# A change to a kernel

A Trainium2 kernel in Tile for eight cores. Each change is traced through the code before it is run; then its result is given, and at the end why.

## The inputs

From the reference program:

~~~python
D_MODEL = 1024
BATCH = 1
SEQ = 2048
DEPTH = 2
CTX_LEN = 256
GRID_W = 64
Q_BLOCK = 128
ROPE_THETA = 10000.0
EPS = 1e-6
MLA_HEADS = 6
MLA_Q_RANK = 256
MLA_KV_RANK = 128
MLA_NOPE = 64
MLA_ROPE = 32
MLA_V = 64
MLA_WIDTH = MLA_HEADS * MLA_V
GQA_HEADS = 6
GQA_KV_HEADS = 2
GQA_HEAD_DIM = 64
GQA_WIDTH = GQA_HEADS * GQA_HEAD_DIM
CONV_CH = 256
CONV_K = 31
MIX_WIDTH = MLA_WIDTH + GQA_WIDTH + CONV_CH
L_MLA_KV = 0
L_MLA_KR = L_MLA_KV + MLA_KV_RANK
L_GQA_K = L_MLA_KR + MLA_ROPE
L_GQA_V = L_GQA_K + GQA_KV_HEADS * GQA_HEAD_DIM
KV_COLS = L_GQA_V + GQA_KV_HEADS * GQA_HEAD_DIM
OFF_MLA_Q = 0
OFF_KV = OFF_MLA_Q + MLA_Q_RANK
OFF_GQA_Q = OFF_KV + KV_COLS
OFF_CONV = OFF_GQA_Q + GQA_WIDTH
OFF_GATE = OFF_CONV + 2 * CONV_CH
IN_COLS = OFF_GATE + MIX_WIDTH
kernel_name = "hybrid_mla_gqa_conformer_dit"
_drawn_inputs = setup_float32
def setup_float32(seed: int = 0) -> dict:
    key = jax.random.key(0)
    ks = jax.random.split(key, 24)
    f32 = jnp.float32
    nrm = lambda k, shape, s: jax.random.normal(k, shape, f32) * s
    L, D = DEPTH, D_MODEL
    return {
        'x': nrm(ks[0], (BATCH, SEQ, D), 1.0),
        'c': nrm(ks[1], (BATCH, D), 1.0),
        'ctx': nrm(ks[2], (BATCH, CTX_LEN, D), 1.0),
        'c_ctx': nrm(ks[3], (D,), 1.0),
        'norm_w': 1.0 + nrm(ks[4], (L, D), 0.05),
        'w_mod': nrm(ks[5], (L, D, 3 * D), 0.5 * D ** -0.5),
        'b_mod': nrm(ks[6], (L, 3 * D), 0.02),
        'w_in': nrm(ks[7], (L, D, IN_COLS), D ** -0.5),
        'mla_q_norm': 1.0 + nrm(ks[8], (L, MLA_Q_RANK), 0.05),
        'mla_w_uq': nrm(ks[9], (L, MLA_Q_RANK, MLA_HEADS * (MLA_NOPE + MLA_ROPE)), MLA_Q_RANK ** -0.5),
        'mla_kv_norm': 1.0 + nrm(ks[10], (L, MLA_KV_RANK), 0.05),
        'mla_w_ukv': nrm(ks[11], (L, MLA_KV_RANK, MLA_HEADS * (MLA_NOPE + MLA_V)), MLA_KV_RANK ** -0.5),
        'gqa_q_norm': 1.0 + nrm(ks[12], (L, GQA_HEAD_DIM), 0.05),
        'gqa_k_norm': 1.0 + nrm(ks[13], (L, GQA_HEAD_DIM), 0.05),
        'conv_dw_w': nrm(ks[14], (L, CONV_K, CONV_CH), CONV_K ** -0.5),
        'conv_dw_b': nrm(ks[15], (L, CONV_CH), 0.02),
        'conv_ln_w': 1.0 + nrm(ks[16], (L, CONV_CH), 0.05),
        'conv_ln_b': nrm(ks[17], (L, CONV_CH), 0.02),
        'conv_pw_w': nrm(ks[18], (L, CONV_CH, CONV_CH), CONV_CH ** -0.5),
        'conv_pw_b': nrm(ks[19], (L, CONV_CH), 0.02),
        'w_out': nrm(ks[20], (L, MIX_WIDTH, D), MIX_WIDTH ** -0.5),
        'final_norm_w': 1.0 + nrm(ks[21], (D,), 0.05),
    }
def setup_float32(seed=0):
    import zlib
    import numpy as np
    out = dict(_drawn_inputs(seed))
    spreads = {}
    factors = {'ctx': 8.0,
     'c_ctx': 7.48,
     'norm_w': 8.0,
     'b_mod': 6.087,
     'mla_q_norm': 8.0,
     'mla_w_uq': 4.122,
     'mla_kv_norm': 8.0,
     'gqa_q_norm': 8.0,
     'gqa_k_norm': 8.0,
     'conv_dw_b': 8.0,
     'conv_ln_w': 8.0,
     'conv_ln_b': 8.0,
     'conv_pw_b': 8.0}
    for name, (base, spread) in spreads.items():
        noise = np.random.default_rng([zlib.crc32(name.encode()), seed]).standard_normal(out[name].shape)
        drawn = base * np.exp(spread * noise) if base else spread * noise
        out[name] = __import__('jax').numpy.asarray(drawn.astype(out[name].dtype))
    for name, factor in factors.items():
        out[name] = (out[name] * factor).astype(out[name].dtype)
    return out
def setup_inputs():
    return {k: jnp.asarray(v).astype(jnp.bfloat16) for k, v in setup_float32(0).items()}
~~~

## The kernel

This version passes the check below. Parts that the changes do not touch are left out, as marked.

~~~python
import numpy as np
import concourse.bass as bass
from concourse import mybir
from concourse.masks import make_identity
F32, F16, BF16 = mybir.dt.float32, mybir.dt.float16, mybir.dt.bfloat16
AF, ALU, AX = mybir.ActivationFunctionType, mybir.AluOpType, mybir.AxisListType
ALL = ("core_a", "core_b", "hbm")
GROUPS = [list(range(8))]
EPS = 1e-6
KONE = 64.0
def input_shard_spec():
    return {
        "x": (None, ALL, None),
        "ctx": (None, ALL, None),
        "w_mod": (None, None, ALL),
    }
def _rope_tables():
    tab = np.zeros((8, 3, 128, 192), np.float32)
    def cs(dim, row, col):
        half = dim // 4
        fr = 10000.0 ** (-np.arange(half, dtype=np.float64) / half)
        ar, ac = row[:, None] * fr[None], col[:, None] * fr[None]
        c = np.concatenate([np.cos(ar), np.cos(ar), np.cos(ac), np.cos(ac)], 1)
        s = np.concatenate([-np.sin(ar), np.sin(ar), -np.sin(ac), np.sin(ac)], 1)
        return c, s
    for r in range(8):
        for t in range(2):
            pos = r * 256 + t * 128 + np.arange(128)
            c, s = cs(32, pos // 64, pos % 64)
            tab[r, t, :, 0:32], tab[r, t, :, 32:64] = c, s
            c, s = cs(64, pos // 64, pos % 64)
            tab[r, t, :, 64:128], tab[r, t, :, 128:192] = c, s
        tab[r, 2, :, 0:32] = 1.0
        tab[r, 2, :, 64:128] = 1.0
    return tab.reshape(24, 128, 192)
TILES = [(0, 128), (128, 128), (256, 32)]
def kernel(tc, ins, outs):
    nc = tc.nc
    out = outs[0]
    V, S, P, T, SY = nc.vector, nc.scalar, nc.gpsimd, nc.tensor, nc.sync
    pid = nc.partition_id()
    from contextlib import ExitStack
    es = ExitStack()
    with es:
        cst = es.enter_context(tc.sbuf_pool(name="cst", bufs=1))
        wp = es.enter_context(tc.sbuf_pool(name="wp", bufs=1))
        st = es.enter_context(tc.sbuf_pool(name="st", bufs=2))
        kp = es.enter_context(tc.sbuf_pool(name="kp", bufs=1))
        dr = es.enter_context(tc.tile_pool(name="dr", bufs=1, space=bass.MemoryType.DRAM))
        pp = es.enter_context(tc.psum_pool(name="pp", bufs=2))
        cnt = [0]
        def ps_mm(dtype=F32, free=512):
            cnt[0] += 1
            return pp.tile([128, free], dtype, name=f"mm{cnt[0]}", tag="mm", bufs=3)
        def ps_st():
            cnt[0] += 1
            return pp.tile([128, 512], F32, name=f"st{cnt[0]}", tag="st", bufs=3)
        def ps_o(dtype=F32, free=512):
            cnt[0] += 1
            return pp.tile([128, free], dtype, name=f"po{cnt[0]}", tag="po", bufs=2)
        SLOT = {}
        for nm in ("xhat", "xb0", "xb1", "xb2", "gb0", "gb1", "ob"):
            SLOT[nm] = ("big4", 4096, 3)
        for nm in ("kv", "sq", "qb", "sqq", "q32", "ropeA", "ropeB", "gq", "gk", "h32", "otmp", "cx", "c32", "z", "junk", "ccv"):
            SLOT[nm] = ("mid", 2560, 8)
        for nm in ("th", "zz", "scp"):
            SLOT[nm] = ("sm", 1280, 5)
        for nm in ("h0", "h1", "KS0", "KS1", "pt"):
            SLOT[nm] = ("A", 4608, 5)
        def stage():
            t = stile([128, 2048], F16, "stg")
            return [t[:, q * 768:(q + 1) * 768].rearrange("p (h d) -> p h d", h=6) for q in range(2)]
        SLOT["stg"] = SLOT["diag"] = ("big4", 4096, 3)
        SLOT["fw"] = ("big4", 4096, 3)
        def stile(shape, dtype, tag, bufs=None):
            cnt[0] += 1
            if tag in SLOT:
                slot, size, bufs = SLOT[tag]
                es_ = mybir.dt.size(dtype)
                free = int(np.prod(shape[1:]))
                t = st.tile([128, size // es_], dtype, name=f"{tag}{cnt[0]}", tag=slot, bufs=bufs)
                v = t[0:shape[0], 0:free]
                if len(shape) == 3:
                    v = v.rearrange("p (a b) -> p a b", b=shape[2])
                return v
            return st.tile(shape, dtype, name=f"{tag}{cnt[0]}", tag=tag, bufs=bufs)
        id32 = cst.tile([128, 128], F32, name="id32")
        id16 = cst.tile([128, 128], F16, name="id16")
        idb = cst.tile([128, 128], BF16, name="idb")
# ... lines 90 to 92 left out
        mhalf = cst.tile([128, 16], F32, name="mhalf")
        V.memset(mhalf[:], -0.5)
        vecc = cst.tile([16, 128], BF16, name="vecc")
        S.dma_start(out=vecc[0:8, :], in_=ins["c"][:, :].flatten().rearrange("(r p) -> r p", p=128))
        S.dma_start(out=vecc[8:16, :], in_=ins["c_ctx"][:].rearrange("(r p) -> r p", p=128))
        vec = cst.tile([86, 128], BF16, name="vec")
        row = {}
        at = 0
        for nm, n in (("norm_w", 16), ("b_mod", 48), ("mla_q_norm", 4),
                      ("mla_kv_norm", 2), ("conv_dw_b", 4), ("conv_ln_w", 4), ("conv_ln_b", 4), ("conv_pw_b", 4)):
            ap = ins[nm]
            flat = ap[:] if len(ap.shape) == 1 else ap[:, :].flatten()
            S.dma_start(out=vec[at:at + n, :], in_=flat.rearrange("(r p) -> r p", p=128))
            row[nm] = at
            at += n
        dww = cst.tile([124, 128], BF16, name="dww")
        S.dma_start(out=dww[:], in_=ins["conv_dw_w"][:, :, :].flatten().rearrange("(r p) -> r p", p=128))
        wmt = wp.tile([128, 8, 1024], BF16, name="wmt", tag="w_out", bufs=1)
        wm = [wmt[:].rearrange("p a b -> p (a b)")[:, l * 3072:(l + 1) * 3072].rearrange("p (k n) -> p k n", k=8) for l in range(2)]
        for l in range(2):
            SY.dma_start(out=wm[l], in_=ins["w_mod"][l, :, :].rearrange("(k p) n -> p k n", p=128))
        x = [cst.tile([n, 1024], F32, name=f"x{i}") for i, (o, n) in enumerate(TILES)]
        xb = [stile([n, 1024], BF16, f"xb{i}", bufs=1) for i, (o, n) in enumerate(TILES)]
        SY.dma_start(out=xb[0][:], in_=ins["x"][0, 0:128, :])
        SY.dma_start(out=xb[1][:], in_=ins["x"][0, 128:256, :])
        SY.dma_start(out=xb[2][:], in_=ins["ctx"][0, :, :])
        WG = ((256, 672), (1056, 1184, 1312, 1440), (1184, 1312, 1440, 1568), (0, 256), (672, 1056),
              (1568, 1952), (1952, 2336), (2336, 2592))
        def load_weights(l, gate=None, first=0):
            src = ins["w_in"][l, :, :].rearrange("(k p) n -> p k n", p=128)
            wmap = {}
            def load_in(gs):
                for gi in gs:
                    g = WG[gi]
                    w = wp.tile([128, 8, 416], BF16, name=f"w{l}_{gi}", tag="w_in", bufs=3)
                    at_ = 0
                    if gate is not None and gi >= first:
                        V.tensor_copy(w[:, 0, 0:1], gate)
                    for a, b in zip(g[::2], g[1::2]):
                        SY.dma_start(out=w[:, :, at_:at_ + b - a], in_=src[:, :, a:b])
                        wmap[a, b] = (w, at_ - a)
                        at_ += b - a
            def get(k, a, b):
                for (x0, x1), (w, sh) in wmap.items():
                    if x0 <= a and b <= x1:
                        return w[:, k, a + sh:b + sh]
                assert 0, (a, b)
            load_in((0,))
            uq = wp.tile([128, 2, 576], BF16, name=f"uq{l}", tag="uq", bufs=1)
            SY.dma_start(out=uq[:], in_=ins["mla_w_uq"][l, :, :].rearrange("(k p) n -> p k n", p=128))
            ukv = wp.tile([128, 768], BF16, name=f"ukv{l}", tag="ukv", bufs=1)
            SY.dma_start(out=ukv[:], in_=ins["mla_w_ukv"][l, :, :])
            load_in((1, 2, 3, 4, 5, 6, 7))
            pw = wp.tile([128, 2, 256], BF16, name=f"pw{l}", tag="pw", bufs=2)
            SY.dma_start(out=pw[:], in_=ins["conv_pw_w"][l, :, :].rearrange("(k p) n -> p k n", p=128))
            return get, uq, ukv, pw
        def load_wout(l):
            wo = wp.tile([128, 8, 1024], BF16, name=f"wo{l}", tag="w_out", bufs=1)
            SY.dma_start(out=wo[:], in_=ins["w_out"][l, :, :].rearrange("(k p) n -> p k n", p=128))
            return wo
        rope = cst.tile([128, 3, 192], F32, name="rope")
        rtab = nc.inline_tensor(_rope_tables(), name="rope_tab")
        P.dma_start(out=rope[:], in_=rtab[bass.ds(pid * 3, 3), :, :].rearrange("t p f -> p t f"))
        gqw = cst.tile([128, 2, 2, 64], BF16, name="gqw")
        for j, nm in enumerate(("gqa_q_norm", "gqa_k_norm")):
            P.dma_start(out=gqw[:, j, :, :], in_=ins[nm][:, :].partition_broadcast(128))
        for i, (o, n) in enumerate(TILES):
            V.tensor_copy(x[i][:], xb[i][:])
        VC_ = cst.tile([128, 16], F32, name="VCv")
# ... lines 162 to 164 left out
        VT = cst.tile([128, 86], F32, name="VT")
# ... lines 166 to 168 left out
        DWT = cst.tile([128, 2, 31, 2], F32, name="DWT")
# ... lines 170 to 173 left out
        th = cst.tile([128, 16], F32, name="cth")
        S.activation(th[:], cc, AF.Tanh, scale=0.5)
        sc = cst.tile([128, 16], F32, name="csc")
        V.scalar_tensor_tensor(sc[:], th[:], 1.0, cc, op0=ALU.add, op1=ALU.mult)
        V.tensor_scalar(sc[:], sc[:], 0.5, None, op0=ALU.mult)
        s4 = cst.tile([128, 8, 4], F16, name="s4")
# ... lines 180 to 182 left out
        modS = cst.tile([128, 3, 2, 2], F32, name="modS")
        modR = cst.tile([128, 8, 12], F32, name="modR")
# ... lines 185 to 194 left out
        def allgather(dst, src, pattern):
            with tc.collective(replica_groups=GROUPS, shared_outs=[dst], sems=1) as cc_:
                (recv,) = cc_.sems
                inc = cc_.remote_dma_broadcast_einops(dst, src, remote_sem=recv, repeat=pattern)
                cc_.wait_inc(recv, inc, acquire=[dst])
        modI = modS
        allgather(modR[:], modS[:].rearrange("p j l s -> p (j l s)"), "R p f -> S p R f")
        wts = load_weights(0, modR[:, 0, 0:1], 1)
        MB = cst.tile([128, 24, 2, 2], F32, name="MB")
        modv = modR[:].rearrange("p r (j l s) -> p (r j) l s", j=3, l=2)
        bm = VT[:, row["b_mod"]:row["b_mod"] + 48].rearrange("p (l k) -> p k l", l=2)
        for s in range(2):
            V.tensor_tensor(MB[:, :, :, s], modv[:, :, :, s], bm, op=ALU.add)
        G = cst.tile([128, 2, 2, 8], F32, name="G")
        for l in range(2):
            for s in range(2):
                V.scalar_tensor_tensor(G[:, l, s, :], MB[:, 8:16, l, s], 1.0,
                                       VT[:, row["norm_w"] + 8 * l: row["norm_w"] + 8 * l + 8],
                                       op0=ALU.add, op1=ALU.mult)
        def gate_bcast(l, s):
            gb = stile([128, 1024], F32, f"gb{s}", bufs=1)
            for hh in range(2):
                pg = ps_mm()
                for j in range(4):
                    gc = stile([128, 128], F32, "gcol")
                    V.tensor_copy(gc[:], MB[:, 16 + hh * 4 + j, l, s:s + 1].broadcast_to([128, 128]))
                    T.matmul(pg[:, j * 128:(j + 1) * 128], gc[:], id32[:], start=True, stop=True)
                S.copy(gb[:, hh * 512:(hh + 1) * 512], pg[:])
            return gb
        def rstd_of(ss, n, w, scale):
            ms = stile([128, 8], F32, "ms")
            rs = stile([128, 8], F32, "rs", bufs=6)
            P.tensor_scalar(ms[0:n, 0:w], ss, scale, EPS, op0=ALU.mult, op1=ALU.add)
            P.tensor_tensor(rs[0:n, 0:w], ms[0:n, 0:w], mhalf[0:n, 0:w], op=ALU.pow)
            return rs[0:n, 0:w]
        KB = [kp.tile([128, 8, 288], F16, name=f"kb{i}") for i in range(6)]
        for i, kb in enumerate(KB):
            V.memset(kb[96:128, :, :], KONE if i < 4 else 0.0)
        kbn = [0, 0]
        negX = [cst.tile([128, 97], F16, name=f"negX{i}") for i in range(4)]
        for z in negX:
            P.memset(z[:], 0.0)
        nx = [0]
        HR = cst.tile([128, 10, 120], F16, name="HR")
        P.memset(HR[:], 0.0)
        def layer(l, wts):
            w, uq, ukv, pw = wts
            last = l == 1
            hilo = l == 0
            parts = 2 if hilo else 1
            hh = [stile([128, 8, 288], F16, f"h{i}", bufs=1) for i in range(parts)]
            xhs = []
            for i, (o, n) in enumerate(TILES):
                junk = stile([128, 1024], BF16, "junk", bufs=1)
                ss = stile([128, 1], F32, "ss", bufs=3)
                S.activation(junk[0:n, :], x[i][:], AF.Square, accum_out=ss[0:n, :])
                rs = rstd_of(ss[0:n, :], n, 1, 1.0 / 1024)
                xh = stile([128, 1024], F32, "xhat")
                V.tensor_scalar(xh[0:n, :], x[i][:], rs, None, op0=ALU.mult)
                xhs.append(xh)
            for k in range(8):
                pt = ps_mm()
                for i, (o, n) in enumerate(TILES):
                    T.transpose(pt[:, o:o + n], xhs[i][0:n, k * 128:(k + 1) * 128], id32[0:n, 0:n])
                for s, o, n in ((0, 0, 256), (1, 256, 32)):
                    if hilo or k % 2 == 0:
                        S.activation(hh[0][:, k, o:o + n], pt[:, o:o + n], AF.Identity,
                                     bias=MB[:, k, l, s:s + 1], scale=G[:, l, s, k:k + 1])
                    else:
                        V.tensor_scalar(hh[0][:, k, o:o + n], pt[:, o:o + n], G[:, l, s, k:k + 1],
                                        MB[:, k, l, s:s + 1], op0=ALU.mult, op1=ALU.add)
                if hilo:
# ... lines 267 to 273 left out
            for tab, j, f in ((Cq, 0, 0.125), (Ck, 1, 1.0)):
                gw = gqw[:, j, l, :]
                for i in range(3):
                    V.scalar_tensor_tensor(tab[:, i, 0, :], rope[:, i, 64:128], f, gw, op0=ALU.mult, op1=ALU.mult)
                    sv = rope[:, i, 128:192].rearrange("p (a h f) -> p a h f", a=2, h=2)
                    gv = gw.rearrange("p (a h f) -> p a h f", a=2, h=2)
                    ov = tab[:, i, 1, :].rearrange("p (a h f) -> p a h f", a=2, h=2)
                    for q in range(2):
                        V.scalar_tensor_tensor(ov[:, :, q, :], sv[:, :, q, :], f, gv[:, :, 1 - q, :],
                                               op0=ALU.mult, op1=ALU.mult)
            def do_rope(src, n, nh, d, ct, stb, tag):
                A = stile([128, 6, 64], F32, "ropeA")
                B = stile([128, 6, 64], F32, "ropeB")
# ... lines 287 to 298 left out
            def inproj(ps, o, n, a, b, k_parts):
                for k in range(8):
                    for q in range(k_parts):
                        T.matmul(ps, hh[q][:, k, o:o + n], w(k, a, b), start=(k == 0 and q == 0),
                                 stop=(k == 7 and q == k_parts - 1))
            def normT(src, n, nk, rs, grow, gscale, res):
# ... lines 305 to 311 left out
                c32 = stile([128, 2, 128], F32, "c32")
                chi = stile([128, 2, 128], F16, "chi", bufs=3)
                clo = stile([128, 2, 128], F16, "clo", bufs=3) if hilo else None
                for j in range(nk):
                    gcol = VT[:, grow + j:grow + j + 1]
# ... lines 317 to 322 left out
            def split(dst, src, sl):
                S.copy(dst[0][sl], src)
                if hilo:
                    V.tensor_tensor(dst[1][sl], src, dst[0][sl], op=ALU.subtract)
            def heads_T(stg, dst, n, o, h0, nh, rows):
                for q in range(parts):
                    r = rows[q]
                    pt = ps_o(F16, 1024)
                    for h in range(nh):
                        T.transpose(pt[0:r, h * n:(h + 1) * n], stg[q][0:n, h, 0:r], id16[0:n, 0:n])
                    (S.copy if q == 0 else V.tensor_copy)(dst[q][0:r, h0:h0 + nh, o:o + n],
                                                          pt[0:r, 0:nh * n].rearrange("p (h n) -> p h n", h=nh))
            def interleave(gens):
                gens = list(gens)
                while gens:
                    for g in list(gens):
                        try:
                            next(g)
                        except StopIteration:
                            gens.remove(g)
            KS = [stile([96, 8, 288], F16, f"KS{i}", bufs=1) for i in range(parts)]
            VS = stile([128, 2, 8, 65], F16, "VS", bufs=1)
            VCt = stile([32, 8, 65], F16, "VCt", bufs=1)
            VCS = stile([16, 2, 8, 65], F16, "VCS", bufs=1)
            P.memset(VS[:, :, :, 64:65], 1.0)
            P.memset(VCt[:, :, 64:65], 1.0)
            def kv_chain(i):
                o, n = TILES[i]
                ps = ps_mm()
                inproj(ps[0:n, 0:416], o, n, 256, 672, parts)
                kv = stile([128, 416], F32, "kv")
                S.copy(kv[0:n, :], ps[0:n, 0:416])
                yield
                sq = stile([128, 416], F32, "sq")
                ss = stile([128, 8], F32, "kss", bufs=3)
                S.activation(sq[0:n, 0:128], kv[0:n, 0:128], AF.Square, accum_out=ss[0:n, 0:1])
                S.activation(sq[0:n, 160:288], kv[0:n, 160:288], AF.Square)
                V.tensor_reduce(ss[0:n, 1:3], sq[0:n, 160:288].rearrange("p (g d) -> p g d", g=2), axis=AX.X, op=ALU.add)
                V.tensor_scalar(ss[0:n, 1:3], ss[0:n, 1:3], 2.0, None, op0=ALU.mult)
                rs = rstd_of(ss[0:n, 0:3], n, 3, 1.0 / 128)
                yield
                ct = []
                yield from normT(kv[0:n, 0:128], n, 1, rs[:, 0:1], row["mla_kv_norm"] + l, 1.0, ct)
                pks = []
                for g in range(2):
                    pk = ps_mm()
                    for q in range(parts):
                        T.matmul(pk[0:n, 0:384], ct[q][:, 0, 0:n], ukv[:, g * 384:(g + 1) * 384], start=(q == 0), stop=(q == parts - 1))
                    pks.append(pk[0:n, 0:384].rearrange("p (h d) -> p h d", h=3))
                vdst = VS[:, i, :, :] if i < 2 else VCt[:]
                stg = stage()
                for g in range(2):
                    split(stg, pks[g][:, :, 0:64], (slice(0, n), slice(g * 3, g * 3 + 3), slice(0, 64)))
                    S.copy(vdst[:, g * 3:g * 3 + 3, 0:64], pks[g][:, :, 64:128])
                P.tensor_copy(vdst[:, 6:8, 0:64], kv[0:n, 288:416].rearrange("p (g d) -> p g d", g=2))
                kr = do_rope(kv[0:n, 128:160].unsqueeze(1), n, 1, 32, rope[0:n, i, 0:32], rope[0:n, i, 32:64], "kr")
                split(stg, kr.broadcast_to([n, 6, 32]), (slice(0, n), slice(0, 6), slice(64, 96)))
                yield
                heads_T(stg, KS, n, o, 0, 6, (96, 96))
                yield
                stg = stage()
                for q in range(parts):
                    P.memset(stg[q][0:n, 0:2, 64:96], 0.0)
                gk = stile([128, 2, 64], F32, "gk")
                V.tensor_tensor(gk[0:n], kv[0:n, 160:288].rearrange("p (g d) -> p g d", g=2),
                                rs[:, 1:3].unsqueeze(2).broadcast_to([n, 2, 64]), op=ALU.mult)
                gr = do_rope(gk[0:n], n, 2, 64, Ck[0:n, i, 0, :], Ck[0:n, i, 1, :], "gk")
                split(stg, gr, (slice(0, n), slice(0, 2), slice(0, 64)))
                yield
                heads_T(stg, KS, n, o, 6, 2, (96, 96))
            interleave(kv_chain(i) for i in range(3))
            SY.dma_start(out=VCS[:, 0, :, :], in_=VCt[0:16])
            SY.dma_start(out=VCS[:, 1, :, :], in_=VCt[16:32])
            KD = [dr.tile([96, 8, 8 * 288], F16, name=f"KD{l}_{q}") for q in range(parts)]
            VX = cst.tile([128, 8, 1040], F16, name=f"VX{l}", tag="VX")
            VC = cst.tile([128, 1040], F16, name=f"VC{l}", tag="VC")
            ntok = 256 if last else 288
            YC = stile([128, 2, 348], F16, "YC", bufs=1)
            if not last:
                P.memset(YC[:], 0.0)
            HB = stile([128, 2, 4, 15], F16, "HB", bufs=1)
            if last:
                P.memset(HB[:], 0.0)
            def chmajor(ps, a):
                for k in range(8):
                    T.matmul(ps, w(k, a, a + 128), hh[0][:, k, 0:ntok], start=(k == 0), stop=(k == 7))
            for c in range(2):
                pa, pg = ps_st(), ps_st()
                chmajor(pg[:, 0:ntok], 1312 + c * 128)
                chmajor(pa[:, 0:ntok], 1056 + c * 128)
                th = stile([128, 288], F32, "th")
                S.activation(th[:, 0:ntok], pg[:, 0:ntok], AF.Tanh, scale=0.5)
                V.scalar_tensor_tensor(YC[:, c, 15:271], th[:, 0:256], 1.0, pa[:, 0:256], op0=ALU.add, op1=ALU.mult)
                if not last:
                    V.scalar_tensor_tensor(YC[:, c, 301:333], th[:, 256:288], 1.0, pa[:, 256:288], op0=ALU.add, op1=ALU.mult)
            P.tensor_copy(HB[:, :, 0, :], YC[:, :, 15:30])
            P.tensor_copy(HB[:, :, 1, :], YC[:, :, 256:271])
            if not last:
                P.tensor_copy(HB[:, :, 2, :], YC[:, :, 301:316])
                P.tensor_copy(HB[:, :, 3, :], YC[:, :, 318:333])
            sends = [(KD[q][:, :, :], KS[q][:].rearrange("p h t -> p (h t)"), "R p f -> S p R f") for q in range(parts)]
            sends += [(VX[:], VS[:].rearrange("p a h d -> p (a h d)"), "R p f -> S p R f"),
                      (VC[:], VCS[:].rearrange("p a h d -> p (a h d)"), "R p f -> S (R p) f"),
                      (HR[:, 1:9, :], HB[:].rearrange("p c s t -> p (c s t)"), "R p f -> S p R f")]
            with tc.collective(replica_groups=GROUPS, shared_outs=[d for d, _, _ in sends], sems=len(sends)) as cc_:
                incs = [cc_.remote_dma_broadcast_einops(d, a, remote_sem=sm, repeat=pat)
                        for (d, a, pat), sm in zip(sends, cc_.sems)]
                for (d, a, pat), sm, inc in zip(sends, cc_.sems, incs):
                    cc_.wait_inc(sm, inc, acquire=[d])
            gT = stile([128, 8, 288], F16, "gT", bufs=1)
            def gates(j):
                pg = ps_st()
                chmajor(pg[:, 0:ntok], 1568 + j * 128)
                th = stile([128, 288], F32, "th")
                S.activation(th[:, 0:ntok], pg[:, 0:ntok], AF.Tanh, scale=0.5)
                V.scalar_tensor_tensor(gT[:, j, 0:ntok], th[:, 0:ntok], 1.0, pg[:, 0:ntok], op0=ALU.add, op1=ALU.mult)
            QS = [stile([128, 12, 288], F16, f"QS{i}", bufs=1) for i in range(parts)]
            def q_chain(i):
                o, n = TILES[i]
                qb = stile([128, 640], F32, "qb")
                for a, b, w0 in ((0, 256, 0), (256, 640, 416)):
                    ps = ps_mm()
                    inproj(ps[0:n, 0:b - a], o, n, a + w0, b + w0, parts)
                    S.copy(qb[0:n, a:b], ps[0:n, 0:b - a])
                yield
                sq = stile([128, 640], F32, "sqq", bufs=1)
                ss = stile([128, 8], F32, "kss", bufs=3)
                S.activation(sq[0:n, 0:256], qb[0:n, 0:256], AF.Square, accum_out=ss[0:n, 0:1])
                S.activation(sq[0:n, 256:640], qb[0:n, 256:640], AF.Square)
                V.tensor_reduce(ss[0:n, 1:7], sq[0:n, 256:640].rearrange("p (g d) -> p g d", g=6), axis=AX.X, op=ALU.add)
                V.tensor_scalar(ss[0:n, 1:7], ss[0:n, 1:7], 4.0, None, op0=ALU.mult)
                rs = rstd_of(ss[0:n, 0:7], n, 7, 1.0 / 256)
                yield
                ct = []
                yield from normT(qb[0:n, 0:256], n, 2, rs[:, 0:1], row["mla_q_norm"] + 2 * l, 96.0 ** -0.5, ct)
                q32 = stile([128, 6, 96], F32, "q32")
                for g in range(2):
                    pq = ps_mm()
                    for k in range(2):
                        for q in range(parts):
                            T.matmul(pq[0:n, 0:288], ct[q][:, k, 0:n], uq[:, k, g * 288:(g + 1) * 288],
                                     start=(k == 0 and q == 0), stop=(k == 1 and q == parts - 1))
                    S.copy(q32[0:n, g * 3:g * 3 + 3, :], pq[0:n, 0:288].rearrange("p (h d) -> p h d", h=3))
# ... lines 466 to 490 left out
            for c in range(2):
                V.tensor_copy(YC[:, c, 0:15], HR[:, bass.ds(pid, 1), c * 60 + 15:c * 60 + 30].rearrange("p a t -> p (a t)"))
                V.tensor_copy(YC[:, c, 271:286], HR[:, bass.ds(pid + 2, 1), c * 60:c * 60 + 15].rearrange("p a t -> p (a t)"))
                if not last:
                    V.tensor_copy(YC[:, c, 286:301], HR[:, bass.ds(pid, 1), c * 60 + 45:c * 60 + 60].rearrange("p a t -> p (a t)"))
                    V.tensor_copy(YC[:, c, 333:348], HR[:, bass.ds(pid + 2, 1), c * 60 + 30:c * 60 + 45].rearrange("p a t -> p (a t)"))
            wd = 256 if last else 318
            CVs = {}
# ... lines 499 to 501 left out
                def diags(u):
                    dg[u] = stile([128, 16, 128], BF16, "diag")
                    for t in range(u * 16, min(31, u * 16 + 16)):
                        V.tensor_scalar(dg[u][:, t % 16, :], idb[:], DWT[:, l, t, c:c + 1], None, op0=ALU.mult)
# ... lines 506 to 516 left out
            yT = gT
            cT = stile([128, 2, 288], F16, "cT", bufs=1)
            def conv_ln(i):
                    o, n = TILES[i]
                    co = o if i < 2 else 286
                    pt = ps_mm()
                    for c in range(2):
                        T.transpose(pt[0:n, c * 128:(c + 1) * 128], CVs[c][:, co:co + n], id32[:])
                    stt = stile([128, 6], F32, "bns")
                    mv = stile([128, 2], F32, "bna")
                    V.bn_stats(stt[0:n], pt[0:n, 0:256])
                    V.bn_aggr(mv[0:n], stt[0:n])
                    rs = rstd_of(mv[0:n, 1:2], n, 1, 1.0)
                    z = stile([128, 256], F32, "z")
                    V.tensor_scalar(z[0:n], pt[0:n, 0:256], mv[0:n, 0:1], rs, op0=ALU.subtract, op1=ALU.mult)
                    yield
                    pt2 = ps_mm()
                    for c in range(2):
                        T.transpose(pt2[:, c * 128:c * 128 + n], z[0:n, c * 128:(c + 1) * 128], id32[0:n, 0:n])
                    for c in range(2):
                        zz = stile([128, 128], F32, "zz")
                        lw, lb = row["conv_ln_w"] + 2 * l + c, row["conv_ln_b"] + 2 * l + c
                        V.tensor_scalar(zz[:, 0:n], pt2[:, c * 128:c * 128 + n], VT[:, lw:lw + 1], VT[:, lb:lb + 1],
                                        op0=ALU.mult, op1=ALU.add)
                        th = stile([128, 288], F32, "th")
                        S.activation(th[:, 0:n], zz[:, 0:n], AF.Tanh, scale=0.5)
                        V.scalar_tensor_tensor(cT[:, c, o:o + n], th[:, 0:n], 1.0, zz[:, 0:n], op0=ALU.add, op1=ALU.mult)
            def conv_pw():
                hb = stile([128, 2], F32, "hb")
                V.tensor_scalar(hb[:], VT[:, row["conv_pw_b"] + 2 * l:row["conv_pw_b"] + 2 * l + 2], 0.5, None, op0=ALU.mult)
                for m in range(2):
                    pc = ps_mm()
                    for c in range(2):
                        T.matmul(pc[:, 0:ntok], pw[:, c, m * 128:(m + 1) * 128], cT[:, c, 0:ntok], start=(c == 0), stop=(c == 1))
                    tmp = stile([128, 288], F32, "th")
                    S.activation(tmp[:, 0:ntok], pc[:, 0:ntok], AF.Identity, bias=hb[:, m:m + 1], scale=0.25)
                    V.tensor_tensor(yT[:, 6 + m, 0:ntok], tmp[:, 0:ntok], gT[:, 6 + m, 0:ntok], op=ALU.mult)
            KT, KC = {}, {}
            def load_one(kh, q):
                cnt[0] += 1
                kt = KB[kbn[0] % 4 if q == 0 else 4 + kbn[1] % 2]
                kbn[q] += 1
                cols = slice(kh * 288, (kh + 1) * 288)
                if hilo and kh >= 6 and q == 1:
                    SY.dma_start(out=kt[0:64, :, :], in_=KD[0][0:64, :, cols])
                    SY.dma_start(out=kt[64:128, :, :], in_=KD[1][0:64, :, cols])
                else:
                    SY.dma_start(out=kt[0:96, :, :], in_=KD[q][:, :, cols])
                kc = kp.tile([128, 2, 8, 16], F16, name=f"kc{cnt[0]}", tag=f"kc{q}", bufs=4 - 2 * q)
                P.tensor_copy(kc[:], kt[:, :, 256:288].rearrange("p r (a t) -> p a r t", a=2))
                KC[kh, q] = kc
                KT.setdefault(kh, {})[q] = kt
            def load_hi(kh):
                if kh not in KT:
                    load_one(kh, 0)
            def load_lo(kh):
                if hilo and 1 not in KT[kh]:
                    load_one(kh, 1)
            O = {}
            def new_o(j):
                O[j] = [stile([n, 2, 64], F16, f"O{i}") for i, (o, n) in enumerate(TILES)]
            def finish_pair(j):
                for i, (o, n) in enumerate(TILES[0:2] if last else TILES):
                    pt = ps_mm(F16, 1024)
                    T.transpose(pt[:, 0:n], O[j][i][:].rearrange("p h d -> p (h d)"), id16[0:n, 0:n])
                    V.tensor_tensor(yT[:, j, o:o + n], pt[:, 0:n], gT[:, j, o:o + n], op=ALU.mult)
            def kvh(h):
                return h if h < 6 else 6 + (h - 6) // 3
            def neg_dve(mx, n):
                z = negX[nx[0] % 4]
                nx[0] += 1
                m1 = stile([128, 1], F32, "m1", bufs=4)
                V.tensor_reduce(m1[0:n], mx, axis=AX.X, op=ALU.max, negate=True)
                V.tensor_scalar(z[0:n, 96:97], m1[0:n], 1.0 / KONE, None, op0=ALU.mult)
                return z
            def neg_pe(h, z, n, o):
                pr = ps_mm()
                T.matmul(pr[0:97, 0:n], z[0:n, :], id16[0:n, 0:n], start=True, stop=True)
                V.tensor_copy(QS[1 if hilo and h >= 6 else 0][96:97, h, o:o + n], pr[96:97, 0:n])
            MX, NZ = {}, {}
            def s_part(h, j):
                kt = KT[kvh(h)][0]
                kr_ = 96 if hilo and h >= 6 else 128
                if j == 10:
                    ps = ps_mm()
                    T.matmul(ps[0:32, 0:256], QS[0][0:kr_, h, 256:288], kt[0:kr_, :, 256:288], start=True, stop=True)
                    NZ[h, 2] = neg_dve(ps[0:32, 0:256], 32)
                    return
# ... lines 605 to 611 left out
                if p < 4:
                    T.matmul(ps[:, :], q, kt[0:kr_, 2 * p:2 * p + 2, 0:256], start=True, stop=True)
                else:
                    T.matmul(ps[:, 0:256], q, kt[0:kr_, :, 256:288], start=True, stop=True)
                if (last and p in (1, 3)) or (h >= 6 and p == 1):
                    sc = stile([128, 512], BF16, "scp")
# ... lines 618 to 622 left out
                if p == 4:
                    NZ[h, t] = neg_dve(mx[:], 128)
            def kchunk(kh, a_, rows, c):
                kt = KT[kh][a_]
                if c < 16:
                    return kt[0:rows, c // 2, (c % 2) * 128:(c % 2) * 128 + 128]
                a = c - 16
                return KC[kh, a_][0:rows, a, :, :].rearrange("p r t -> p (r t)")
            def vchunk(c, kh):
                if c < 16:
                    b = (c % 2) * 520 + kh * 65
                    return VX[:, c // 2, b:b + 65]
                b = (c - 16) * 520 + kh * 65
                return VC[:, b:b + 65]
            def st_mm(ps, kt, c, h, o, n):
                prods = [(0, 0)]
                if hilo:
                    prods = [(0, 1), (1, 0), (0, 0)] if h < 6 else [(1, 0), (0, 1)]
                for i, (a, b) in enumerate(prods):
                    T.matmul(ps, kchunk(kvh(h), a, 128, c), QS[b][:, h, o:o + n], start=(i == 0), stop=(i == len(prods) - 1))
            queue = []
            def pump(keep):
                while len(queue) > keep:
                    queue.pop(0)()
            def pv_group(h, g, pts, po):
                for c in (2 * g, 2 * g + 1):
                    for t in range(2):
                        T.matmul(po[:, t * 65:(t + 1) * 65], pts[c // 8][:, c % 8, t * 128:(t + 1) * 128],
                                 vchunk(c, kvh(h)), start=(c == 0 and t == 0), stop=(c == 17 and t == 1),
                                 skip_group_check=True)
            def pv_end(h, po, ptc):
                if ptc is not None:
                    for a in range(2):
                        T.matmul(po[0:32, 130:195], ptc[:, a * 32:(a + 1) * 32], vchunk(16 + a, kvh(h)),
                                 start=(a == 0), stop=(a == 1), skip_group_check=True)
                rz = stile([128, 4], F32, "rz")
                V.reciprocal(rz[:, 0:2], po[:, 0:130].rearrange("p (t d) -> p t d", t=2)[:, :, 64])
                for t in range(2):
                    V.tensor_scalar(O[h // 2][t][:, h % 2, :], po[:, t * 65:t * 65 + 64], rz[:, t:t + 1], 0.5, op0=ALU.mult, op1=ALU.mult)
                if ptc is not None:
                    V.reciprocal(rz[0:32, 2:3], po[0:32, 194:195])
                    V.tensor_scalar(O[h // 2][2][:, h % 2, :], po[0:32, 130:194], rz[0:32, 2:3], 0.5, op0=ALU.mult, op1=ALU.mult)
            def slot(idx, order, extra):
                h = order[idx]
                if idx + 1 < len(order):
                    for t in range(2 if last else 3):
                        o, n = TILES[t]
                        neg_pe(order[idx + 1], NZ[order[idx + 1], t], n, o)
                if idx + 3 < len(order):
                    load_hi(kvh(order[idx + 3]))
                if h % 2 == 0:
                    new_o(h // 2)
                sp = list(range(10 if last else 11)) if idx + 2 < len(order) else []
                pts, po, ptc = [], ps_o(), None
                kt = KT[kvh(h)]
                for g in range(9):
                    ps = ps_st()
                    for c in range(2):
                        st_mm(ps[:, c * 256:(c + 1) * 256], kt, 2 * g + c, h, 0, 256)
                    if g % 4 == 0:
                        pt = stile([128, 8, 256], BF16, "pt")
# ... lines 684 to 686 left out
                    queue.append(lambda g=g: pv_group(h, g, pts, po))
                    for _ in range(2 if len(sp) > 9 - g else 1):
                        if sp:
                            s_part(order[idx + 2], sp.pop(0))
                    if g == 4 and not last:
                        ps = ps_mm()
                        for a in range(2):
                            st_mm(ps[:, a * 32:(a + 1) * 32], kt, 16 + a, h, 256, 32)
                        ptc = stile([128, 64], BF16, "ptc")
                        S.activation(ptc[:], ps[:, 0:64], AF.Exp)
                    pump(3)
                    if extra:
                        extra.pop(0)()
                if idx + 2 < len(order):
                    load_lo(kvh(order[idx + 2]))
                queue.append(lambda: pv_end(h, po, ptc))
# ... lines 703 to 705 left out
            order = list(range(12))
            with tc.manual_schedule(engines={mybir.EngineType.PE}):
                for a in range(3):
                    load_hi(kvh(order[a]))
# ... lines 710 to 725 left out
                    elif idx == 4:
                        gens = [conv_ln(i) for i in range(2 if last else 3)]
                        for _ in range(2):
                            for ge in gens:
                                extra.append(lambda ge=ge: next(ge, None))
                    elif idx == 5:
                        extra = [lambda: None, conv_pw]
                    slot(idx, order, extra)
                pump(0)
            for i, (o, n) in enumerate(TILES[0:2] if last else TILES):
                if i != 1:
                    gb = gate_bcast(l, 0 if i < 2 else 1)
                for a in (0, 512):
                    ps = ps_mm()
                    for k in range(8):
                        T.matmul(ps[0:n, :], yT[:, k, o:o + n], wo[:, k, a:a + 512], start=(k == 0), stop=(k == 7))
                    tmp = stile([128, 512], F32, "otmp")
                    V.tensor_tensor(tmp[0:n], ps[0:n, :], gb[0:n, a:a + 512], op=ALU.mult)
                    P.tensor_tensor(x[i][:, a:a + 512], x[i][:, a:a + 512], tmp[0:n], op=ALU.add)
            return nwts
        nw = layer(0, wts)
        layer(1, nw)
        fw = stile([128, 1024], BF16, "fw")
        P.dma_start(out=fw[:], in_=ins["final_norm_w"][:].partition_broadcast(128))
        ob = stile([128, 2, 1024], BF16, "ob")
        fin = [cst.tile([128, 8, 1024], BF16, name="fin0", tag="VX"),
               wp.tile([128, 8, 1024], BF16, name="fin1", tag="w_out", bufs=1)]
        for i in range(2):
            junk = stile([128, 1024], F32, "xhat")
            ss = stile([128, 1], F32, "ss", bufs=3)
            S.activation(junk[:], x[i][:], AF.Square, accum_out=ss[:])
            rs = rstd_of(ss[:], 128, 1, 1.0 / 1024)
            V.scalar_tensor_tensor(ob[:, i, :], x[i][:], rs, fw[:], op0=ALU.mult, op1=ALU.mult)
        with tc.collective(replica_groups=GROUPS, shared_outs=[f[:] for f in fin], sems=2) as cc_:
            incs = [cc_.remote_dma_broadcast_einops(fin[i][:], ob[:, i, :], remote_sem=cc_.sems[i], repeat="R p f -> S p R f")
                    for i in range(2)]
            for i in range(2):
                cc_.wait_inc(cc_.sems[i], incs[i], acquire=[fin[i][:]])
        ov = out[0, :, :].rearrange("(r i p) f -> i p r f", r=8, i=2)
        for i in range(2):
            for g in range(2):
                SY.dma_start(out=ov[i, :, g * 4:g * 4 + 4, :], in_=fin[i][:, g * 4:g * 4 + 4, :])
~~~

## The check

Each version is built for the chip and then run in the instruction-level simulator with its race detector on. The run must end, and the outputs must be finite and agree with the reference within bounds. A version can fail by a data race, a semaphore race, a deadlock, NaN or inf, wrong values, a read of memory that it has not written, or a refusal by the build. The simulator fills memory that was never written with NaN and refuses most reads of bytes that still belong to an earlier tile. Tile gives a tile its slot at its first write; tiles of one tag take their slots in the order in which the code first writes them, while other ready work may be reordered; a deadlock over slots is found when the kernel is built.

## Change 1, to the kernel above

~~~diff
--- before.py
+++ after.py
@@ -2,6 +2,7 @@
 import concourse.bass as bass
 from concourse import mybir
 from concourse.masks import make_identity
+from concourse.replica_groups import get_cc_xor_peer_info
 F32, F16, BF16 = mybir.dt.float32, mybir.dt.float16, mybir.dt.bfloat16
 AF, ALU, AX = mybir.ActivationFunctionType, mybir.AluOpType, mybir.AxisListType
 ALL = ("core_a", "core_b", "hbm")
@@ -228,8 +229,11 @@
             P.tensor_tensor(rs[0:n, 0:w], ms[0:n, 0:w], mhalf[0:n, 0:w], op=ALU.pow)
             return rs[0:n, 0:w]
         KB = [kp.tile([128, 8, 288], F16, name=f"kb{i}") for i in range(6)]
-        for i, kb in enumerate(KB):
-            V.memset(kb[96:128, :, :], KONE if i < 4 else 0.0)
+        KCB = [kp.tile([128, 2, 8, 16], F16, name=f"kcb{i}") for i in range(6)]
+        def init_kb():
+            for i in range(6):
+                V.memset(KB[i][96:128, :, :], KONE if i < 4 else 0.0)
+                V.memset(KCB[i][96:128, :, :, :], KONE if i < 4 else 0.0)
         kbn = [0, 0]
         negX = [cst.tile([128, 97], F16, name=f"negX{i}") for i in range(4)]
         for z in negX:
@@ -391,6 +395,8 @@
                 yield
                 heads_T(stg, KS, n, o, 6, 2, (96, 96))
             interleave(kv_chain(i) for i in range(3))
+            if l == 0:
+                init_kb()
             SY.dma_start(out=VCS[:, 0, :, :], in_=VCt[0:16])
             SY.dma_start(out=VCS[:, 1, :, :], in_=VCt[16:32])
             KD = [dr.tile([96, 8, 8 * 288], F16, name=f"KD{l}_{q}") for q in range(parts)]
@@ -424,11 +430,12 @@
             sends += [(VX[:], VS[:].rearrange("p a h d -> p (a h d)"), "R p f -> S p R f"),
                       (VC[:], VCS[:].rearrange("p a h d -> p (a h d)"), "R p f -> S (R p) f"),
                       (HR[:, 1:9, :], HB[:].rearrange("p c s t -> p (c s t)"), "R p f -> S p R f")]
-            with tc.collective(replica_groups=GROUPS, shared_outs=[d for d, _, _ in sends], sems=len(sends)) as cc_:
-                incs = [cc_.remote_dma_broadcast_einops(d, a, remote_sem=sm, repeat=pat)
-                        for (d, a, pat), sm in zip(sends, cc_.sems)]
-                for (d, a, pat), sm, inc in zip(sends, cc_.sems, incs):
-                    cc_.wait_inc(sm, inc, acquire=[d])
+            for part in (sends[0:1], sends[1:]):
+                with tc.collective(replica_groups=GROUPS, shared_outs=[d for d, _, _ in part], sems=len(part)) as cc_:
+                    incs = [cc_.remote_dma_broadcast_einops(d, a, remote_sem=sm, repeat=pat)
+                            for (d, a, pat), sm in zip(part, cc_.sems)]
+                    for (d, a, pat), sm, inc in zip(part, cc_.sems, incs):
+                        cc_.wait_inc(sm, inc, acquire=[d])
             gT = stile([128, 8, 288], F16, "gT", bufs=1)
             def gates(j):
                 pg = ps_st()
@@ -554,16 +561,19 @@
             KT, KC = {}, {}
             def load_one(kh, q):
                 cnt[0] += 1
-                kt = KB[kbn[0] % 4 if q == 0 else 4 + kbn[1] % 2]
+                bi = kbn[0] % 4 if q == 0 else 4 + kbn[1] % 2
+                kt, kc = KB[bi], KCB[bi]
                 kbn[q] += 1
                 cols = slice(kh * 288, (kh + 1) * 288)
+                pieces = [(0, 96, KD[q])]
                 if hilo and kh >= 6 and q == 1:
-                    SY.dma_start(out=kt[0:64, :, :], in_=KD[0][0:64, :, cols])
-                    SY.dma_start(out=kt[64:128, :, :], in_=KD[1][0:64, :, cols])
-                else:
-                    SY.dma_start(out=kt[0:96, :, :], in_=KD[q][:, :, cols])
-                kc = kp.tile([128, 2, 8, 16], F16, name=f"kc{cnt[0]}", tag=f"kc{q}", bufs=4 - 2 * q)
-                P.tensor_copy(kc[:], kt[:, :, 256:288].rearrange("p r (a t) -> p a r t", a=2))
+                    pieces = [(0, 64, KD[0]), (64, 128, KD[1])]
+                for a, b, kd in pieces:
+                    SY.dma_start(out=kt[a:b, :, :], in_=kd[0:b - a, :, cols])
+                for a, b, kd in pieces:
+                    for u in range(2):
+                        SY.dma_start(out=kc[a:b, u, :, :],
+                                     in_=kd[0:b - a, :, kh * 288 + 256 + u * 16:kh * 288 + 272 + u * 16])
                 KC[kh, q] = kc
                 KT.setdefault(kh, {})[q] = kt
             def load_hi(kh):
@@ -757,11 +767,20 @@
             rs = rstd_of(ss[:], 128, 1, 1.0 / 1024)
             V.scalar_tensor_tensor(ob[:, i, :], x[i][:], rs, fw[:], op0=ALU.mult, op1=ALU.mult)
         with tc.collective(replica_groups=GROUPS, shared_outs=[f[:] for f in fin], sems=2) as cc_:
-            incs = [cc_.remote_dma_broadcast_einops(fin[i][:], ob[:, i, :], remote_sem=cc_.sems[i], repeat="R p f -> S p R f")
-                    for i in range(2)]
-            for i in range(2):
-                cc_.wait_inc(cc_.sems[i], incs[i], acquire=[fin[i][:]])
-        ov = out[0, :, :].rearrange("(r i p) f -> i p r f", r=8, i=2)
-        for i in range(2):
-            for g in range(2):
-                SY.dma_start(out=ov[i, :, g * 4:g * 4 + 4, :], in_=fin[i][:, g * 4:g * 4 + 4, :])
+            ov = out[0, :, :].rearrange("(r i p) f -> i p r f", r=8, i=2)
+            for arm in tc.SwitchCoreId([mybir.EngineType.Pool, mybir.EngineType.SP], n=128):
+                r = arm.logical % 8
+                if r:
+                    peer = get_cc_xor_peer_info(arm.logical, r)
+                    for i in range(2):
+                        cc_.remote_dma(fin[i][:, r, :], ob[:, i, :], remote_sem=cc_.sems[i], pid=peer.peer_pid,
+                                       routing_id=peer.peer_routing_id, dma_engine_mask=peer.peer_dma_mask)
+                else:
+                    cc_.wait_entry_barrier(synchronizes=[f[:] for f in fin])
+                    inc = sum(bin(get_cc_xor_peer_info(arm.logical + q, q).peer_dma_mask).count("1") for q in range(1, 8))
+                    for i in range(2):
+                        SY.dma_start(out=ov[i, :, 0, :], in_=ob[:, i, :])
+                    for i in range(2):
+                        cc_.wait_inc(cc_.sems[i], inc, acquire=[fin[i][:]])
+                        for a, b in ((1, 4), (4, 8)):
+                            SY.dma_start(out=ov[i, :, a:b, :], in_=fin[i][:, a:b, :])
~~~

### Trace

1. The hunks, in order.
 - Hunk 1 imports `get_cc_xor_peer_info`.
 - Hunk 2 adds six fixed tiles `KCB` of [128, 2, 8, 16] F16 in pool `kp`, and moves the `KB` memsets into `init_kb()`, which also sets `KCB` rows 96:128.
 - Hunk 3 calls `init_kb()` after the `kv_chain` work, in layer 0 only.
 - Hunk 4 splits the layer collective in two: `sends[0:1]`, then `sends[1:]`.
 - Hunk 5 replaces the rotating `kc` tiles and their Pool copy by SP DMAs from `KD` into `KCB`.
 - Hunk 6 replaces the final all-gather by a gather through `remote_dma` inside `SwitchCoreId` arms, with output stores in the `r == 0` arm only.

2. Space in `kp`. One kc tile holds 2*8*16*2 = 512 bytes per partition. Before, tag `kc0` had 4 buffers and `kc1` had 2, which is 6*512 = 3072 bytes. Now `kcb0` to `kcb5` are 6*512 = 3072 bytes. There is no growth.

3. Initial contents. Are rows 96:128 written before the first read? `init_kb()` sits before the attention block of layer 0, and both the first `load_one` and every matmul on `KB` come later in the code. It runs once, and layer 1 reuses the same tiles. `KB[0..3]` and `KCB[0..3]` get 64.0, and numbers 4 and 5 get 0.0. The old copy moved all 128 rows of `kt`, so kc rows 96:128 held the same constants. The memsets are VectorE writes to SBUF at partition 96, 32 rows, with no inputs, so the two-input quadrant warning does not apply. Closed by `V.memset(KCB[i][96:128, :, :, :], KONE if i < 4 else 0.0)`.

4. Do later loads spoil those rows? With q = 0, `pieces = [(0, 96, KD[q])]`, so rows 96:128 stay at 64.0 through both layers. With q = 1 and kh < 6 it is the same with zeros. With q = 1 and kh = 6 or 7, the pieces (0, 64) and (64, 128) overwrite all rows of numbers 4 and 5. Those are the seventh and eighth lo loads (`kbn[1]` = 6 and 7), the last of layer 0. Layer 1 has `parts = 1`, so it never uses numbers 4 and 5. Closed.

5. Indices of the new DMA. The old copy gave kc[p, a, r, t] = kt[p, r, 256 + 16a + t], and kt[p, r, j] = KD[p, r, kh*288 + j]. The new one writes `kc[a:b, u, :, :]`, shape [b-a, 8, 16], from columns kh*288 + 256 + 16u up to kh*288 + 272 + 16u.
 - kh = 0, u = 0: columns 256 to 272.
 - kh = 3, u = 1: columns 1136 to 1152.
 - kh = 7, u = 1: columns 2288 to 2304, exactly the end of 8*288 = 2304.
 For the second piece, `kd[0:64]` goes to rows 64:128, as for kt. On the SBUF side, partitions come from dim 0 alone, as the Trainium skill's SBUF page requires. One DMA has 96*8 = 768 short runs, far below the 65,535 per engine of its DMA page. Short runs cost time only.

6. Could a new load overwrite a kc tile that is still needed? Slot idx loads hi for order[idx+3].
 - idx = 0 loads kh 3 into number 3, which is unused.
 - idx = 1 loads kh 4 into number 0, whose kh 0 was read by `st_mm` in slot 0.
 - idx = 3 loads kh 6 into number 2, whose kh 2 ended in slot 2.
 - idx = 6 loads kh 7 into number 3, ended in slot 3.
 Lo loads come at the end of slot idx for order[idx+2]. At idx = 4, kh 6 takes number 4, last used by h = 4, whose `st_mm` calls precede `load_lo`. The deferred `pv_group` reads `VX` and `VC`, not `KCB`. Each overwrite is thus traced after its readers, and Tile supplies the waits. The lines left out of `slot` are not needed for this.

7. Could these waits close a cycle on SP? The kc DMA waits for matmuls that read the old kc. They are in the slots that also read the old kt, and the kt DMA already waits for those. All these PE instructions come earlier in the code than the load. No instruction waits on its own successor. The pool slots of kc have disappeared, so there is one fewer slot wait.

8. The split collective. Layer 0 has sends KD[0], KD[1], VX, VC, HR: one, then four. Layer 1 has KD[0], VX, VC, HR: one, then three. Every part is non-empty and every core traces the same order. `sems=len(part)` matches the zip, so no semaphore is shared by two sends. Each destination is acquired by its own wait. KD[1] is read only by lo loads, after the second part. All source tiles are written before both parts. Closed.

9. The final gather: who sends where? A core with r = logical % 8 nonzero uses `get_cc_xor_peer_info(arm.logical, r)`, and r XOR r = 0, so cores 1 to 7 all target core 0 of the group. Core 1 writes `fin[i][:, 1, :]`, core 4 writes column 4, core 7 column 7: disjoint blocks of [128, 1024] BF16, with `ob[:, i, :]` of the same shape and dtype. Column 0 is not written, but the reads are `(1, 4)` and `(4, 8)`, so column 0 is never read. Its output comes from `ov[i, :, 0, :]` out of core 0's own `ob`. Columns 0 to 7 are covered once for each i.

10. The counts. Core 0 waits on one semaphore per i, for the sum over q = 1..7 of the bits in `peer_dma_mask` of core q with peer offset q. Those are the masks the seven senders pass, one transfer each per i, so if each masked engine adds one, the wait is met exactly when all seven have landed. i = 0 and i = 1 do not share a semaphore. The printed lines do not define the increment unit; the Trainium skill's DMA page describes one per participating engine, which agrees.

11. Can a sender write into `fin` while core 0 still uses VX or the w_out slot? Core 0 calls `wait_entry_barrier(synchronizes=[...])` explicitly, because it issues no send. The senders have no explicit call; as in the old broadcast, also without one, the readiness wait would lie in the send. The builder's code for `remote_dma` is not printed, so this is residual risk. The stores of received blocks follow `wait_inc(..., acquire=[fin[i][:]])`.

12. Is every output written? Cores 1 to 7 now store nothing to `out`; before, all eight stored the whole result. If the check reads the replicated output from core 0 of the group, the result is complete; if it compares every core, seven copies are unwritten. No printed line settles this. The arms are built with real core numbers, and the stores were deliberately kept on one core, whose result is complete by step 9.

13. Weighing. The K changes preserve bytes, space and order. The riskiest new access is the remote write into `fin` on core 0, closed by `cc_.wait_inc(cc_.sems[i], inc, acquire=[fin[i][:]])` with a matching count. What remains is the unseen builder behaviour of step 11 and the output copies of step 12. No certain fault is found, so a pass is forecast, with unwritten output on the other cores as the main doubt.

Verdict before the run: it passes the check (chance of passing: 77 in 100).

### Result

The version passed the check.

## Why change 1 passed

A near version read memory that it had not written, or went out of bounds:

~~~text
concourse.bass_interp.WorkerFailure: Worker process crashed during simulation: 2 (exit code 1), 3 (exit code 1), 4 (exit code 1), 5 (exit code 1), 6 (exit code 1), 7 (exit code 1), 8 (exit code 1)
Worker 2 raised RuntimeError: Attempt to read data for sbuf tensor fin0_6565 (id: 808) accessed memory that's potentially conflicting with
- VX1_4233 (line 403, id: 512)
(The other workers' errors are in this exception's `raised`, and on stderr.)
~~~

From that version to this one:

~~~diff
--- before.py
+++ after.py
@@ -768,5 +768,6 @@
             V.scalar_tensor_tensor(ob[:, i, :], x[i][:], rs, fw[:], op0=ALU.mult, op1=ALU.mult)
         with tc.collective(replica_groups=GROUPS, shared_outs=[f[:] for f in fin], sems=2) as cc_:
-            for arm in tc.SwitchCoreId([mybir.EngineType.Pool], n=128):
+            ov = out[0, :, :].rearrange("(r i p) f -> i p r f", r=8, i=2)
+            for arm in tc.SwitchCoreId([mybir.EngineType.Pool, mybir.EngineType.SP], n=128):
                 r = arm.logical % 8
                 if r:
@@ -774,14 +775,12 @@
                     for i in range(2):
                         cc_.remote_dma(fin[i][:, r, :], ob[:, i, :], remote_sem=cc_.sems[i], pid=peer.peer_pid,
-                                       routing_id=peer.peer_routing_id,
-                                       dma_engine_mask=peer.peer_dma_mask)
+                                       routing_id=peer.peer_routing_id, dma_engine_mask=peer.peer_dma_mask)
                 else:
                     cc_.wait_entry_barrier(synchronizes=[f[:] for f in fin])
                     inc = sum(bin(get_cc_xor_peer_info(arm.logical + q, q).peer_dma_mask).count("1") for q in range(1, 8))
                     for i in range(2):
+                        SY.dma_start(out=ov[i, :, 0, :], in_=ob[:, i, :])
+                    for i in range(2):
                         cc_.wait_inc(cc_.sems[i], inc, acquire=[fin[i][:]])
-        ov = out[0, :, :].rearrange("(r i p) f -> i p r f", r=8, i=2)
-        for i in range(2):
-            S.dma_start(out=ov[i, :, 0, :], in_=ob[:, i, :])
-            for a, b in ((1, 4), (4, 8)):
-                SY.dma_start(out=ov[i, :, a:b, :], in_=fin[i][:, a:b, :])
+                        for a, b in ((1, 4), (4, 8)):
+                            SY.dma_start(out=ov[i, :, a:b, :], in_=fin[i][:, a:b, :])
~~~

The weakest place is the final gather, because only the core with `r == 0` receives anything. For r = 1 to 7, `cc_.remote_dma(fin[i][:, r, :], ob[:, i, :], ...)` pushes both blocks to core 0, and nothing fills the sender's own `fin`. `fin0` carries `tag="VX"`, so on a sender those bytes still belong to layer 1's `VX1`.

The near version shows the effect. Its stores from `fin[i][:, a:b, :]` stood after the switch, so every core ran them. Workers 2 to 8 failed, seven of eight; these are likely cores 1 to 7. The message, printed for worker 2, names `fin0_6565` against `VX1_4233`.

The passing version adds `mybir.EngineType.SP` to the switch and puts the stores under `else`. Only core 0 then reads `fin`. There `acquire=[fin[i][:]]` makes later reads wait for the announced count. The reads cover columns 1 to 7, all received. Column 0 comes from core 0's own `ob[:, i, :]`.

The deciding rule, a buffer read on a core must have been filled on that core, comes from the message and the code. In the kernel before the change, the broadcast filled `fin` on all eight cores, which made reads everywhere sound.

On a chip. No chip run of this version is shown, and a pass in the simulator leaves that open.

The trace in hindsight. The forecast was right. Step 9 decided it: seven senders fill columns 1 to 7 on core 0, and column 0 is never read. It did not go on to say that `fin` stays unfilled on cores 1 to 7, so that only the move of the reads under `else` protects them; step 12 saw the move but treated it as a question of missing output. One sentence of step 13 is too strong: it says that `wait_inc` closes the remote write into `fin`, but that call makes core 0's later reads of `fin` wait for the count and holds back no sender, so early arrival rests on the readiness of step 11. Step 11 guessed that readiness "would lie in the send", and step 12 guessed that the stores were "deliberately kept on one core". The pass settles for this check that output from core 0 is enough and that the gather ran without a reported race.

To carry over. When an all-gather becomes a gather to one core, check on every other core that no read of the receive buffer remains after the switch, since its slot may still hold an earlier tile.
